# A change to a kernel

A Trainium2 kernel in raw Bass. Each change is traced through the code before it is run; then its result is given, and at the end why.

## The inputs

From the reference program:

~~~python
D_MODEL = 1024
BATCH = 1
SEQ = 512
DEPTH = 2
N_EVEN = (DEPTH + 1) // 2
N_ODD = DEPTH // 2
D_FF = 2816
MIX_WIDTH = D_MODEL
HALF = MIX_WIDTH // 2
CONV_WIDTH = 4
RG_WIDTH = HALF
RG_BLOCKS = 8
RG_BLK = RG_WIDTH // RG_BLOCKS
RG_C = 8.0
ML_HEADS = 4
ML_DH = HALF // ML_HEADS
ML_CHUNK = 64
ML_NORM_EPS = 1e-6
RK_WIDTH = HALF
RK_HEADS = 8
RK_DH = RK_WIDTH // RK_HEADS
RK_DECAY_LORA = 32
RK_A_LORA = 32
RK_G_LORA = 64
RK_NORM_EPS = 64e-5
GLA_HEADS = 4
GLA_DK = 64
GLA_DV = HALF // GLA_HEADS
GLA_GATE_LORA = 16
GLA_TAU = 16.0
GLA_CHUNK = 64
GLA_NORM_EPS = 1e-5
DEEPNORM_ALPHA = (2.0 * DEPTH) ** 0.25
DEEPNORM_BETA = (8.0 * DEPTH) ** -0.25
LN_EPS = 1e-5
EVEN_SIZES = (RG_WIDTH, RG_WIDTH, 2 * HALF, HALF, HALF, 2 * ML_HEADS)
EVEN_IN = sum(EVEN_SIZES)
RK_SIZES = (RK_WIDTH, RK_WIDTH, RK_WIDTH, RK_DECAY_LORA, RK_A_LORA, RK_G_LORA)
RK_IN = sum(RK_SIZES)
GLA_SIZES = (GLA_HEADS * GLA_DK, GLA_HEADS * GLA_DK, HALF, GLA_GATE_LORA, HALF)
GRID_W = 64
NA_KH = 8
def setup_inputs(seed=0):
    out = dict(first_inputs(seed))
    for name, value in second_inputs(seed + 1).items():
        if name != "x":
            out[name + "_2"] = value
    return out
def setup_inputs(seed=0):
    import zlib
    import numpy as np
    out = dict(_drawn_inputs(seed))
    spreads = {}
    factors = {'mem_norm_g_2': 2.716}
    for name, (base, spread) in spreads.items():
        noise = np.random.default_rng([zlib.crc32(name.encode()), seed]).standard_normal(out[name].shape)
        drawn = base * np.exp(spread * noise) if base else spread * noise
        out[name] = __import__('jax').numpy.asarray(drawn.astype(out[name].dtype))
    for name, factor in factors.items():
        out[name] = (out[name] * factor).astype(out[name].dtype)
    return out
~~~

## The kernel

This version passes the check below. Parts that the changes do not touch are left out, as marked.

~~~python
from contextlib import ExitStack, nullcontext
import numpy as np
import concourse.bass as bass
from concourse import mybir
from dataclasses import dataclass
F32 = mybir.dt.float32
F32R = mybir.dt.float32r
ALU = mybir.AluOpType
ACT = mybir.ActivationFunctionType
AX_X = mybir.AxisListType.X
P = 128
S = 512
# ... lines 13 to 35 left out
    def __init__(self, sem, base=PRIME):
        self.sem, self.base = sem, base
    def at(self, n):
        return self.base + n
# ... lines 40 to 62 left out
    at = 0
# ... lines 64 to 114 left out
    at, out = 0, {}
# ... lines 116 to 124 left out
        at = start[name]
# ... lines 126 to 155 left out
    def wait(self, n=None):
# ... lines 157 to 177 left out
def program(nc, t):
# ... lines 179 to 182 left out
    with ctx:
# ... lines 184 to 196 left out
        cols = sb("cols", [P, n_cols])
# ... lines 198 to 202 left out
        bank = [ctx.enter_context(nc.psum_tensor(f"bank{b}", [P, S], F32)) for b in range(8)]
# ... lines 204 to 229 left out
        qk_ready, vt_ready, vt_psum, rows_ready, frame_ready, u_ready = (
            signal(n) for n in ("qk_ready", "vt_ready", "vt_psum", "rows_ready", "frame_ready", "u_ready"))
        score_ready, weight_arg, weight_ready, floor_ready, masked = (
            signal(n) for n in ("score_ready", "weight_arg", "weight_ready", "floor_ready", "masked"))
        attended, h_ready, y_ready, pair_ready = (signal(n) for n in ("attended", "h_ready", "y_ready", "pair_ready"))
# ... lines 235 to 263 left out
        def for_chunks(eng, n, body, unroll=2, peel=2):
            turns = max(0, (n - peel) // unroll)
# ... lines 266 to 269 left out
            else:
                turns = 0
# ... lines 272 to 284 left out
        def linear(pe, out, s, at, kts, hi, lo, first=True, last=True, group=True):
            wh, wl = (w_hi[:, s, :], w_lo[:, s, :]) if isinstance(s, int) else s
            for n, k in enumerate(kts):
# ... lines 288 to 290 left out
                mm = pe.matmul(out, wl[:, w], hi(k), start=False, stop=last and n == len(kts) - 1,
                               skip_group_check=not group)
# ... lines 293 to 298 left out
        with nc.Block() as block:
            @block.sync
            def _(sp):
# ... lines 302 to 310 left out
                sp.dma_start(cols[:, :], t["cols"]).then_inc(loads_done, 16)
# ... lines 312 to 469 left out
        def centre_vector(dve, n, scale, b, before=BEFORE, shift=SHIFT):
# ... lines 471 to 509 left out
        def half_stats(pe, nb, t):
# ... lines 511 to 514 left out
            pe.matmul(b[:, HS:S], const["mean_d"], nb.sq[:, 1, halves[t]], start=False, stop=True,
                      skip_group_check=True).then_inc(half_means[nb.p].sem, 1)
# ... lines 517 to 842 left out
        def even_mixer(l):
            n0 = c_next[0]
            c_next[0] = n0 + EVEN_TILES // 2
            with ExitStack() as scope:
# ... lines 847 to 849 left out
                def at(kb, *shape, rows=P):
                    n = int(np.prod(shape))
                    ap = arena[0:rows, kb * 256:kb * 256 + n]
                    return ap.rearrange("p (a b) -> p a b", b=shape[-1])
                U = at(0, 4, S)
                QK = at(16, 8, S)
                O = at(40, 4, S)
                VT = at(48, S // P, S)
# ... lines 858 to 861 left out
        def even_project(n0, at, U, QK, O, VT, fr, rate, ucol):
# ... lines 863 to 871 left out
            with stage_block(True) as block:
# ... lines 873 to 878 left out
                def _(pe):
# ... lines 880 to 899 left out
                    def turn_u():
                        pe.wait_ge(frame_ready.sem, frame_ready.at(1))
# ... lines 902 to 916 left out
                def _(act):
# ... lines 918 to 933 left out
                    for j in range(n):
                        if j > 1:
                            split(j // 2, j % 2)
                        if j == 0:
                            lam = cols[:, col_at["rg_lambda"]:col_at["rg_lambda"] + 4]
# ... lines 939 to 975 left out
                        elif j == QKK + 1:
                            act.wait_ge(centred.sem, centred.at(1))
                            act.wait_ge(gates_ready.sem, gates_ready.at(16))
                            for st in range(NS):
                                act.wait_ge(vt_psum.sem, vt_psum.at(st + 1))
                                act.activation(VT[:, st, :], bank[4 + st][:, :], ACT.Copy).then_inc(vt_ready.sem, 1)
# ... lines 982 to 998 left out
                def _(dve):
# ... lines 1000 to 1028 left out
                    for j in range(n):
# ... lines 1030 to 1033 left out
                        if j == 1:
                            lam = cols[:, col_at["rg_lambda"]:col_at["rg_lambda"] + 4]
# ... lines 1036 to 1043 left out
                        elif j == RGG:
# ... lines 1045 to 1052 left out
                            dve.tensor_tensor(fr[:, 2, :], rows[:, 0, :], fr[:, 1, :], ALU.subtract).then_inc(frame_ready.sem, 1)
                            dve.wait_ge(frame_ready.sem, frame_ready.at(1))
# ... lines 1055 to 1081 left out
            end_stage(bank_free0=7, bank_free1=6, psum_ready=4, act_chain=4, decay_ready=1, gates_ready=16, inflow_ready=1,
                      y_ready=4, u_ready=4, qk_ready=8, rows_ready=1, frame_ready=1, centred=1, vt_psum=NS + 1, vt_ready=NS,
                      dve_chain=6 * 8 + 3 + 6 + 4 + 8 + 4 * 3, **lead_counts())
        def mlstm(at, U, QK, O, VT, fr, ucol):
            H4, ST = 4, S // P
            scale = float(P) ** -0.5
            W = [at(56 + 8 * m, ST, S) for m in range(2)]
# ... lines 1089 to 1091 left out
            def span(st):
                return slice(st * P, S)
            def score_at(st):
                return bank[min(st, 2)][:, span(st)] if st < 3 else bank[2][:, 0:P]
            with stage_block() as block:
                @block.tensor
                def _(pe):
# ... lines 1099 to 1104 left out
                    def scores(h):
                        pe.wait_ge(inflow_ready.sem, inflow_ready.at(ST * h))
                        for st in range(ST):
                            mm = pe.matmul(score_at(st), QK[:, 4 + h, st * P:(st + 1) * P], QK[:, h, span(st)],
                                           start=True, stop=True)
                        mm.then_inc(score_ready.sem, 1)
                    def sums(h):
                        pe.wait_ge(h_ready.sem, h_ready.at(h))
                        for st in range(ST):
                            pe.wait_ge(masked.sem, masked.at(ST * h + st + 1))
                            pe.matmul(bank[4][:, span(st)], VT[:, st, h * P:(h + 1) * P], W[h % 2][:, st, span(st)],
                                      start=st == 0, stop=st == ST - 1)
                            mm = pe.matmul(bank[5][:, span(st)], const["ones"], W[h % 2][:, st, span(st)],
                                           start=st == 0, stop=st == ST - 1)
                        mm.then_inc(attended.sem, 1)
                    def mean(h):
                        pe.wait_ge(h_ready.sem, h_ready.at(h + 1))
# ... lines 1122 to 1127 left out
                    scores(0)
                    for h in range(H4 + 1):
# ... lines 1130 to 1137 left out
                        if h + 1 < H4:
                            scores(h + 1)
                @block.scalar
                def _(act):
                    def weights(h):
                        act.wait_ge(psum_ready.sem, psum_ready.at(h + 1))
                        act.wait_ge(h_ready.sem, h_ready.at(h - 1))
                        act.activation(EM[:, h % 2, :], bank[7][:, :], ACT.Exp, scale=-1.0).then_inc(floor_ready.sem, 1)
                        act.wait_ge(weight_arg.sem, weight_arg.at(h + 1))
                        for st in range(ST):
# ... lines 1148 to 1185 left out
                def _(dve):
                    ch = Chain(dve, dve_chain)
                    def weight_args(h):
                        dve.wait_ge(psum_ready.sem, psum_ready.at(h + 1))
                        dve.wait_ge(attended.sem, attended.at(h - 1))
                        for st in range(ST):
# ... lines 1192 to 1194 left out
                    def weigh(h):
                        dve.wait_ge(score_ready.sem, score_ready.at(h + 1))
                        dve.wait_ge(weight_ready.sem, weight_ready.at(h + 1))
                        for st in range(ST):
# ... lines 1199 to 1209 left out
                    def divide(h):
                        dve.wait_ge(decay_ready.sem, decay_ready.at(2 * h + 2))
                        dve.wait_ge(rest_ready.sem, rest_ready.at(h - 1))
                        dve.tensor_tensor(H[:, h % 2, :], bank[4][:, :], EM[:, h % 2, :], ALU.mult).then_inc(h_ready.sem, 1)
# ... lines 1214 to 1239 left out
                def _(pool):
                    for h in range(H4 + 1):
                        if h < H4:
                            for st in range(ST):
                                pool.wait_ge(inflow_ready.sem, inflow_ready.at(ST * h + st + 1))
                                d = W[h % 2][:, st, st * P:(st + 1) * P]
                                pool.affine_select(out=d, in_=d, pattern=[[1, P]], compare_op=ALU.is_ge, fill=0.0,
                                                   base=0, channel_multiplier=-1).then_inc(masked.sem, 1)
# ... lines 1248 to 1253 left out
            end_stage(psum_ready=H4, score_ready=H4, weight_arg=H4, weight_ready=H4, inflow_ready=ST * H4, floor_ready=H4,
                      masked=ST * H4, attended=H4, gates_ready=H4, decay_ready=2 * H4, h_ready=H4, mean_ready=H4, centred=H4,
# ... lines 1256 to 1262 left out
                def at(kb, *shape, rows=P):
                    n = int(np.prod(shape))
                    ap = arena[0:rows, int(kb * 256):int(kb * 256) + n]
                    return ap if len(shape) == 1 else ap.rearrange("p (a b) -> p a b", b=shape[1])
# ... lines 1267 to 1274 left out
        def gla(n0, at, RK, one_less, OG, GO, lora, scan_reset):
            n = ODD_TILES // 2
            C, NB, H4 = 64, S // P, 4
            NC = S // C
# ... lines 1279 to 1284 left out
            VT = at(72, NB, S)
            K2T = at(80, 2, S)
            ST = at(84, NC + 1, 2 * P)
# ... lines 1288 to 1294 left out
            with stage_block(True) as block:
# ... lines 1296 to 1306 left out
                def _(pe):
# ... lines 1308 to 1326 left out
                    def turn_k():
                        pe.wait_ge(decay_ready.sem, decay_ready.at(3))
                        pe.wait_ge(vt_ready.sem, vt_ready.at(NB))
                        for b in range(NB):
# ... lines 1331 to 1335 left out
                    def scores(bb):
                        if bb:
                            pe.wait_ge(masked.sem, masked.at(1))
                        for b in (2 * bb, 2 * bb + 1):
                            for h in range(H4):
                                f, k, tok = slice(64 * (h % 2), 64 * (h % 2) + 64), h // 2, slice(b * P, (b + 1) * P)
                                to = 256 * (b % 2) + P * k
                                mm = pe.matmul(bank[6 + h % 2][:, to:to + P], GK[f, k, tok], GQ[f, k, tok],
                                               start=True, stop=True)
                        mm.then_inc(score_ready.sem, 1)
                    def key_values(bb):
                        pe.wait_ge(vt_ready.sem, vt_ready.at(NB + 2))
                        if bb:
                            pe.wait_ge(masked.sem, masked.at(2))
                        for b in (2 * bb, 2 * bb + 1):
                            for c in range(2):
                                tok = slice(C * c, C * c + C)
                                for h in range(H4):
                                    f, k = slice(64 * (h % 2), 64 * (h % 2) + 64), h // 2
                                    src = 256 * (b % 2) + P * k + 64 * (h % 2)
                                    to = 256 * (b % 2) + P * k
                                    mm = pe.matmul(bank[4 + 2 * bb + c][f, to:to + P], K2T[tok, b // 2, src:src + 64],
                                                   VT[tok, b, h * P:(h + 1) * P], start=True, stop=True)
                        mm.then_inc(qk_ready.sem, 1)
                    def two_heads(k):
                        pe.wait_ge(masked.sem, masked.at(2))
                        pe.wait_ge(state_ready.sem, state_ready.at(2 * NC))
                        for h in (2 * k, 2 * k + 1):
                            for b in range(NB):
                                pe.matmul(bank[4 + h][:, b * P:(b + 1) * P], VT[:, b, h * P:(h + 1) * P],
                                          AT[:, b, h * P:(h + 1) * P], start=b == 0, stop=False, skip_group_check=True)
                        for c in range(NC):
                            for r in range(2):
                                f, tok = slice(64 * r, 64 * r + 64), slice(c * C, (c + 1) * C)
                                mm = pe.matmul(bank[4 + 2 * k + r][:, tok], ST[f, c, k * P:(k + 1) * P], GQ[f, k, tok],
                                               start=False, stop=c % 2 == 1, skip_group_check=True)
# ... lines 1372 to 1377 left out
                    for j in range(6, n + 1):
# ... lines 1379 to 1385 left out
                        elif j == 9:
                            turn_k()
                            scores(0)
                        elif j == 10:
                            scores(1)
# ... lines 1391 to 1399 left out
                def _(act):
# ... lines 1401 to 1414 left out
                    def copy_v(b):
                        act.wait_ge(vt_psum.sem, vt_psum.at(b + 1))
                        act.activation(VT[:, b, :], bank[(6, 7, 4, 5)[b]][:, :], ACT.Copy).then_inc(vt_ready.sem, 1)
# ... lines 1418 to 1421 left out
                    for j in range(n):
# ... lines 1423 to 1442 left out
                        elif j == 7:
                            act.wait_ge(frame_ready.sem, frame_ready.at(1))
                            act.activation(E1[:, :, :], CUM[:, :, :], ACT.Exp, scale=tau).then_inc(gates_ready.sem, 1)
                            act.activation(E2[:, :, :], CUM[:, :, :], ACT.Exp, scale=-tau).then_inc(gates_ready.sem, 1)
                            act.activation(dec[:, :, :], CUM[:, :, C - 1::C], ACT.Exp, scale=tau)
                            act.wait_ge(frame_ready.sem, frame_ready.at(2))
                            act.activation(K2[:, :, :], Z[:, :, :], ACT.Exp, scale=tau).then_inc(gates_ready.sem, 1)
                        elif j == 8:
                            for m in range(2):
                                act.wait_ge(vt_psum.sem, vt_psum.at(NB + m + 1))
# ... lines 1453 to 1459 left out
                def _(dve):
                    ch = Chain(dve, dve_chain)
                    split = ahead(split_lo, dve, n0, n, 1)
                    mu = cols[:, col_at["rk_mu"]:col_at["rk_mu"] + 13]
                    ka = cols[:, col_at["rk_k_a"]:col_at["rk_k_a"] + 4]
# ... lines 1465 to 1481 left out
                    def mask_scores(bb):
                        m = mask[:, :].bitcast(mybir.dt.uint32).unsqueeze(1).broadcast_to([P, 2, P])
                        dve.wait_ge(score_ready.sem, score_ready.at(bb + 1))
                        for b in (2 * bb, 2 * bb + 1):
                            for r in range(2):
                                src = bank[6 + r][:, 256 * (b % 2):256 * (b % 2) + 256]
                                ins = dve.copy_predicated(AT[:, b, :].rearrange("p (k r s) -> p k r s", k=2, r=2)[:, :, r, :],
                                                          m, src.rearrange("p (k s) -> p k s", k=2))
                        ins.then_inc(masked.sem, 1)
                    def states(bb):
                        dve.wait_ge(qk_ready.sem, qk_ready.at(bb + 1))
                        for c in range(4 * bb, 4 * bb + 4):
                            if c:
                                dve.wait_ge(state_ready.sem, state_ready.at(2 * c))
                            for k in range(2):
                                src = 256 * (c // 2 % 2) + P * k
                                dve.scalar_tensor_tensor(
                                    out=ST[:, c + 1, k * P:(k + 1) * P], in0=ST[:, c, k * P:(k + 1) * P],
                                    scalar=dec[:, k, c:c + 1], in1=bank[4 + 2 * bb + c % 2][:, src:src + P],
                                    op0=ALU.mult, op1=ALU.add).then_inc(state_ready.sem, 1)
                    for j in range(n):
# ... lines 1503 to 1506 left out
                        if j == 5:
# ... lines 1508 to 1514 left out
                            ins.then_inc(frame_ready.sem, 1)
                            dve.wait_ge(frame_ready.sem, frame_ready.at(1))
                            for k in range(2):
                                cum = CUM[:, k, :].rearrange("p (c s) -> p c s", s=C)
                                ins = dve.tensor_tensor(Z[:, k, :].rearrange("p (c s) -> p c s", s=C),
                                                        cum[:, :, C - 1:C].broadcast_to([P, NC, C]), cum, ALU.subtract)
                            ins.then_inc(frame_ready.sem, 1)
                        elif j == 7:
# ... lines 1523 to 1529 left out
                            dve.wait_ge(vt_psum.sem, vt_psum.at(NB))
                            ch.add(dve.memset(AT[:, :, :], 0.0))
                            ch.add(dve.memset(ST[:, 0, :], 0.0))
                            ch.wait()
                        elif j == 8:
                            mask_scores(0)
                        elif j == 9:
                            mask_scores(1)
# ... lines 1538 to 1544 left out
            end_stage(bank_free0=7, bank_free1=6, product_ready=1, psum_ready=1, vt_psum=NB + 2, decay_ready=3,
                      vt_ready=NB + 2, score_ready=2, qk_ready=2, masked=2, state_ready=2 * NC, attended=H4, act_chain=2,
                      gates_ready=5, frame_ready=2, dve_chain=2 + 13 + 3, **lead_counts())
        def rwkv(at, RK, one_less, OG, GO, lora, reset):
            C, NB, H8 = 32, S // P, 8
            NC = S // C
# ... lines 1551 to 1554 left out
            TT = at(50, C, 32)
            last = at(54, 4, NC)
            masks = at(54.25, 2 * P + C)
            strict, incl, low = masks[:, 0:P], masks[:, P:2 * P], masks[:, 2 * P:2 * P + C]
            rwkv_features(at, RK, one_less, KD, BI, BV, last, masks, kappa, lora, reset)
            rwkv_solve(at, KD, BI, TT, low, OG, GO)
            rwkv_chunks(at, RK, KD, BI, TT, last, strict, incl)
            rwkv_output(at, RK, KD, BV, lora)
        def rwkv_features(at, RK, one_less, KD, BI, BV, last, masks, kappa, lora, reset):
            C = 32
# ... lines 1565 to 1569 left out
            with stage_block() as block:
# ... lines 1571 to 1576 left out
                def _(pe):
                    def low_rank(k):
                        w = slice(k * P, (k + 1) * P)
# ... lines 1580 to 1604 left out
                def _(act):
# ... lines 1606 to 1611 left out
                    def decays(k):
                        cum, cp = CUM[:, k, :], CP[:, k, :]
                        act.wait_ge(frame_ready.sem, frame_ready.at(k + 1))
                        act.wait_ge(r_scaled.sem, r_scaled.at(k - 1))
                        ch.add(act.activation(CE[:, k % 2, :], cum, ACT.Exp, scale=-kappa))
                        ch.add(act.activation(last[:, k, :], cum[:, C - 1::C], ACT.Exp, scale=-kappa))
# ... lines 1618 to 1636 left out
                def _(dve):
                    ch = Chain(dve, dve_chain)
                    def early(k):
# ... lines 1640 to 1649 left out
                        dve.tensor_tensor(CP[:, k, :], CUM[:, k, :], LW[:, k, :], ALU.subtract).then_inc(frame_ready.sem, 1)
# ... lines 1651 to 1659 left out
                    def keys(k):
# ... lines 1661 to 1664 left out
                        dve.tensor_tensor(BI[:, k, :], KD[:, k, :], A[:, k, :], ALU.mult).then_inc(h_ready.sem, 1)
                    def factors(k):
# ... lines 1667 to 1670 left out
                        dve.wait_ge(h_ready.sem, h_ready.at(k + 1))
# ... lines 1672 to 1685 left out
            end_stage(rows_ready=1, gates_ready=4, psum_ready=4, square_ready=4, square_used=4, product_ready=4,
                      attended=4, h_ready=4, scale_ready=8, scaled=4, frame_ready=4, decay_ready=4, r_scaled=4, rest_ready=4, dve_chain=4 * 5, act_chain=4 * 2)
        def rwkv_solve(at, KD, BI, TT, low, OG, GO):
            C, NB, H8 = 32, S // P, 8
            LT = at(72, 32, C)
            LS = at(76, C, C)
            T = at(80, C, C)
            prod = at(84, C * C)
            sq, rs = at(88, 2, S), at(92, 2, S)
            H4 = 4
            with stage_block() as block:
                @block.tensor
                def _(pe):
# ... lines 1699 to 1707 left out
                    for b in range(NB):
                        tok = slice(b * P, (b + 1) * P)
                        pe.wait_ge(masked.sem, masked.at(2 * b - 2))
                        for k in range(4):
                            for r in range(2):
                                f = slice(64 * r, 64 * r + 64)
                                mm = pe.matmul(bank[2 * (b % 2) + r][:, k * P:(k + 1) * P], KD[f, k, tok], BI[f, k, tok],
                                               start=True, stop=True)
                                if k == 3:
                                    mm.then_inc(score_ready.sem, 1)
# ... lines 1718 to 1721 left out
                    pe.wait_ge(masked.sem, masked.at(2 * NB))
                    warm(pe, 0, 27)
                @block.scalar
                def _(act):
# ... lines 1726 to 1737 left out
                    def gain(h):
                        act.wait_ge(y_ready.sem, y_ready.at(h + 1))
                        act.activation(OG[:, h, :], OG[:, h, :], ACT.Copy, scale=col("gla_norm_g", h)).then_inc(h_ready.sem, 1)
                        act.wait_ge(h_ready.sem, h_ready.at(h + 1))
# ... lines 1742 to 1761 left out
                def _(dve):
# ... lines 1763 to 1765 left out
                    ch.add(dve.memset(T[:, :, :].rearrange("p s t -> p (s t)")[:, 0::C + 1], 1.0))
                    for g in range(2 * NB):
                        dve.wait_ge(score_ready.sem, score_ready.at(g + 1))
                        for c in range(4):
                            p = slice(C * c, C * c + C)
                            src = bank[g % 4][p, :].rearrange("p (h s) -> p h s", h=4)[:, :, C * c:C * c + C]
                            ins = dve.tensor_tensor(LT[p, 4 * g:4 * g + 4, :], src,
                                                    low[p, :].unsqueeze(1).broadcast_to([C, 4, C]), ALU.mult)
                        ins.then_inc(masked.sem, 1)
                    dve.wait_ge(masked.sem, masked.at(2 * NB))
                    ch.add(dve.transpose(LS[:, :, :], LT[:, :, :].rearrange("p h s -> p s h")))
                    ch.wait()
                    for i in range(C - 1):
                        rest = C - 1 - i
                        pr = prod[:, 0:(i + 1) * rest].rearrange("p (j s) -> p j s", s=rest)
                        ch.add(dve.tensor_tensor(pr, T[:, 0:i + 1, i:i + 1].broadcast_to([P, i + 1, rest]),
                                                 LS[:, i:i + 1, i + 1:C].broadcast_to([P, i + 1, rest]), ALU.mult))
                        ch.wait()
                        ch.add(dve.tensor_tensor(T[:, 0:i + 1, i + 1:C], T[:, 0:i + 1, i + 1:C], pr, ALU.subtract))
                        ch.wait()
                    dve.transpose(TT[:, :, :], T[:, :, :].rearrange("p s t -> p t s"))
            end_stage(masked=2 * NB, score_ready=2 * NB, dve_chain=3 + 2 * (C - 1), mean_ready=H4, centred=H4,
                      square_ready=H4, square_used=H4, scale_ready=2 * H4, y_ready=H4, h_ready=H4, rounded=H4, rest_ready=H4)
        def rwkv_chunks(at, RK, KD, BI, TT, last, strict, incl):
            C, NB, H8 = 32, S // P, 8
            ident = const["identity"]
            M, A1, A2, BD = (at(56 + 4 * n, H8, P) for n in range(4))
            KDT, VT, BT, KT2, U, U1, SA = (at(72 + 2 * n, S) for n in range(7))
            B2, K2, W1 = (at(86 + 2 * n, 4, P) for n in range(3))
            ST = at(92, 5, 4 * 64)
            DS = at(97, 4 * 64)
# ... lines 1797 to 1816 stand in the diff
                        if 1 <= x <= 2:
                            pe.wait_ge(decay_ready.sem, decay_ready.at(2 * b + x))
                        pe.wait_ge(vt_ready.sem, vt_ready.at(4 * b + x - 1))
# ... lines 1820 to 1830 stand in the diff
                        scores(b, 1)
                        pe.wait_ge(state_ready.sem, state_ready.at(4 * b + 1))
                        scores(b, 2)
                        pe.wait_ge(masked.sem, masked.at(3 * b + 1))
                        pe.wait_ge(vt_ready.sem, vt_ready.at(4 * b + 4))
                        for h in TURNS:
                            mm = pe.matmul(bank[0][:, cells(h)], M[:, h, :], VT[:, cells(h)], start=True, stop=True)
                        mm.then_inc(attended.sem, 1)
                        pe.wait_ge(frame_ready.sem, frame_ready.at(b + 1))
                        for h in TURNS:
                            f, k = heads(h)
                            mm = pe.matmul(bank[1][f, k * P:(k + 1) * P], KDT[:, cells(h)], BD[:, h, :],
                                           start=True, stop=True)
                        mm.then_inc(attended.sem, 1)
                        pe.wait_ge(masked.sem, masked.at(3 * b + 2))
                        pe.wait_ge(u_ready.sem, u_ready.at(3 * b + 1))
                        for h in TURNS:
                            mm = pe.matmul(bank[2][:, cells(h)], BD[:, h, :], U[:, cells(h)], start=True, stop=True)
                        mm.then_inc(attended.sem, 1)
                        pe.wait_ge(u_ready.sem, u_ready.at(3 * b + 3))
                        pe.wait_ge(masked.sem, masked.at(3 * b + 3))
                    def steps(b):
                        for c in range(4):
                            g = 4 * b + c
                            p = slice(C * c, C * c + C)
                            pe.wait_ge(state_ready.sem, state_ready.at(g + 1))
                            for h in TURNS:
                                f, k = heads(h)
                                mm = pe.matmul(bank[3 - 3 * (h // 4)][p, k * 64:k * 64 + 64], W1[f, k, p],
                                               ST[f, g % 5, k * 64:k * 64 + 64], start=True, stop=True)
                            mm.then_inc(qk_ready.sem, 1)
                            for h in TURNS:
                                f, k = heads(h)
                                pe.matmul(bank[4][f, k * 64:k * 64 + 64], KT2[p, cells(h)], VT[p, cells(h)], start=k == 0,
                                          stop=False, skip_group_check=True)
                            pe.wait_ge(h_ready.sem, h_ready.at(g + 1))
                            for h in TURNS:
                                f, k = heads(h)
# ... lines 1869 to 1897 stand in the diff
                    def turned(b, x):
                        out, bk = ((KDT, 6), (BT, 7), (KT2, 6), (VT, 7))[x]
                        act.wait_ge(vt_psum.sem, vt_psum.at(4 * b + x + 1))
                        act.activation(out[:, :], bank[bk][:, :], ACT.Copy).then_inc(vt_ready.sem, 1)
                    def leave(b):
                        for r, bk in ((0, 5), (1, 2)):
                            f = slice(64 * r, 64 * r + 64)
                            ins = act.activation(KD[f, :, b * P:(b + 1) * P],
                                                 bank[bk][f, :].rearrange("p (k t) -> p k t", k=4), ACT.Copy)
                        ins.then_inc(y_ready.sem, 1)
                    for b in range(NB):
                        for x in range(3 if b else 4):
                            turned(b, x)
                        if b:
# ... lines 1912 to 1920 left out
                    act.wait_ge(pair_ready.sem, pair_ready.at(NB))
                    leave(NB - 1)
                @block.gpsimd
                def _(pool):
                    pool.memset(BD[:, :, :], 0.0).then_inc(pool_zero.sem, 1)
                    def ends(b):
                        tok = slice(b * P, (b + 1) * P)
                        if b:
                            pool.wait_ge(vt_psum.sem, vt_psum.at(4 * b - 1))
                        for out, src, off in ((B2, BI, 0), (K2, RK, 4)):
                            for k in range(4):
                                o = out[:, k, :].rearrange("p (c s) -> p c s", s=C)
                                i = src[:, off + k, tok].rearrange("p (c s) -> p c s", s=C)
                                e = last[:, k, 4 * b:4 * b + 4].unsqueeze(2).broadcast_to([P, 4, C])
# ... lines 1935 to 1937 left out
                    for b in range(NB):
                        if b + 1 < NB:
                            ends(b + 1)
                        for c in range(4):
                            g = 4 * b + c
                            pool.wait_ge(state_ready.sem, state_ready.at(g + 1))
                            e = last[:, :, g:g + 1].broadcast_to([P, 4, 64])
                            pool.tensor_tensor(DS[:, :].rearrange("p (k i) -> p k i", k=4),
                                               ST[:, g % 5, :].rearrange("p (k i) -> p k i", k=4), e, ALU.mult)\
                                .then_inc(rest_ready.sem, 1)
                @block.vector
                def _(dve):
                    dve.memset(ST[:, 0, :], 0.0).then_inc(state_ready.sem, 1)
                    dve.wait_ge(pool_zero.sem, pool_zero.at(1))
                    def mask_scores(b, x):
                        out, m = ((M, strict), (A1, incl), (A2, incl))[x]
# ... lines 1954 to 1969 stand in the diff
                        mask_scores(b, 2)
                        dve.wait_ge(u_ready.sem, u_ready.at(3 * b + 3))
                        for c in range(4):
                            g = 4 * b + c
                            p = slice(C * c, C * c + C)
                            dve.wait_ge(qk_ready.sem, qk_ready.at(g + 1))
                            for r in range(2):
                                out, u1 = (a[p, :].rearrange("p (k r i) -> p k r i", k=4, r=2)[:, :, r, :] for a in (SA, U1))
                                ins = dve.scalar_tensor_tensor(
                                    out=out, in0=bank[3 - 3 * r][p, 0:256].rearrange("p (k i) -> p k i", k=4),
                                    scalar=-1.0, in1=u1, op0=ALU.mult, op1=ALU.subtract)
                            ins.then_inc(h_ready.sem, 1)
                            dve.wait_ge(psum_ready.sem, psum_ready.at(g + 1))
# ... lines 1983 to 1988 stand in the diff
                      rest_ready=4 * NB)
        def rwkv_output(at, RK, Y, BV, lora):
            sq, rs = at(56, 4, S), at(64, 4, S)
            with stage_block() as block:
                @block.tensor
                def _(pe):
                    for k in range(4):
                        pe.matmul(bank[4 + k][:, :], const["half_mean"], Y[:, k, :], start=True, stop=True)\
                            .then_inc(mean_ready.sem, 1)
                    for k in range(4):
                        pe.matmul(bank[k][:, :], lora[64:P, k * P:(k + 1) * P], RK[64:P, 12, :], start=True, stop=True)\
                            .then_inc(gates_ready.sem, 1)
                        pe.wait_ge(square_ready.sem, square_ready.at(k + 1))
                        pe.matmul(bank[4 + k][:, :], const["half_mean"], sq[:, k, :], start=True, stop=True)\
# ... lines 2003 to 2102 left out
        def finish_scalar(act, work, n, b, after=0):
# ... lines 2104 to 2107 left out
        def finish_pool(pool, work, after=0):
# ... lines 2109 to 2113 left out
        def finish_tensor(pe, work, after=0):
# ... lines 2115 to 2121 left out
        M = 256
# ... lines 2123 to 2255 left out
        def attend(l, Q, KM, VM, o_hi, o_lo, work, factor):
# ... lines 2257 to 2286 left out
            with ExitStack() as scope:
# ... lines 2288 to 2302 left out
                half = [slice(64 * r, 64 * r + 64) for r in range(2)]
# ... lines 2304 to 2318 left out
                with stage_block() as block:
                    @block.sync
                    def _(sp):
                        def load_bias(p):
# ... lines 2323 to 2325 left out
                            for r in range(2):
                                if p:
                                    sp.wait_ge(score_ready.sem, score_ready.at(2 * unit(p - 1, 1) + r + 1))
# ... lines 2329 to 2352 left out
                    def _(pe):
# ... lines 2354 to 2378 left out
                        def scores(p, d=0):
                            kind, hp, y = pairs_[p]
                            u = unit(p, d)
                            if u:
                                pe.wait_ge(score_ready.sem, score_ready.at(2 * u))
                            for v in range(2):
                                for r in range(2):
                                    f = half[r]
                                    if kind == "d" and not d:
                                        if v:
                                            continue
                                        out, q, k = slice(0, S), Q[f, QB, y::4], Q[f, KB, :]
                                    elif kind == "d":
                                        out, q, k = slice(v * P, (v + 1) * P), Q[f, QB + 1 + v, y::4], Q[f, KB + 1 + v, y::4]
                                    else:
                                        n = 2 * y + v
                                        out, tok = slice(v * 256, (v + 1) * 256), slice(n * P, (n + 1) * P)
                                        if kind == "a":
                                            at = 8 * first_col[n]
                                            q, k = Q[f, QA + hp, tok], Q[f, KA + hp, at:at + 256]
                                        else:
                                            q, k = Q[f, QM + hp, tok], KM[f, hp, :]
                                    mm = pe.matmul(bank[r][:, out], q, k, start=True, stop=True)
                            mm.then_inc(psum_ready.sem, 1)
                        def turn(p):
                            pe.wait_ge(scaled.sem, scaled.at(2 * p + 2))
                            if p:
                                pe.wait_ge(u_ready.sem, u_ready.at(p))
                            else:
                                pe.wait_ge(vt_ready.sem, vt_ready.at(NT))
                            for r in range(2):
                                for j in range(width(p) // P):
                                    out = bank[2 + r][:, j * P:(j + 1) * P] if j < 4 else \
                                        bank[5][:, 256 * r + (j - 4) * P:256 * r + (j - 3) * P]
                                    mm = pe.transpose(out, SC[:, 2 * (p % 2) + r, j * P:(j + 1) * P], ident)
                            mm.then_inc(masked.sem, 1)
                        def values(p):
                            kind, hp, y = pairs_[p]
                            pe.wait_ge(u_ready.sem, u_ready.at(p + 1))
                            pe.wait_ge(o_ready.sem, o_ready.at(p))
                            n = width(p) // P
                            for j in range(n):
                                for r in range(2):
                                    if kind == "d":
                                        v = VB[:, 0, j, half[r]] if j < 4 else VB[:, j - 3, y, half[r]]
                                        out, first, last = slice(0, P), j == 0, j == n - 1
                                    else:
                                        at = 64 * (2 * hp + r)
                                        v = VA[:, 4 * y + j, at:at + 64] if kind == "a" else VM[:, j % 2, at:at + 64]
                                        out, first, last = slice(j // 2 * P, j // 2 * P + P), j % 2 == 0, j % 2 == 1
                                    mm = pe.matmul(bank[4][half[r], out], v, PT[:, 2 * (p % 2) + r, j * P:(j + 1) * P],
                                                   start=first, stop=last, skip_group_check=True)
                            mm.then_inc(attended.sem, 1)
# ... lines 2432 to 2447 left out
                        for n in range(NT):
                            turn_values(n)
                            gate_steps(n, n + 1)
                            if n == 0:
                                scores(0)
                            elif n == 6:
                                scores(0, 1)
                        for p in range(N2 + 1):
                            if p + 1 < N2:
                                scores(p + 1)
                            gate_steps(NT if p == 0 else steps_by(2 * p - 1), steps_by(2 * p))
                            if p + 1 < ND:
                                scores(p + 1, 1)
                            gate_steps(steps_by(2 * p), steps_by(2 * p + 1))
                            if p < N2:
                                turn(p)
                            if p:
                                values(p - 1)
# ... lines 2466 to 2468 left out
                        for j in range(NP):
# ... lines 2470 to 2472 left out
                            if j == 0:
                                for k in range(KT):
                                    pe.wait_ge(split_ready.sem, split_ready.at(k + 1))
                                    for v in range(2):
                                        mm = linear(pe, bank[v][:, :], c % 2, (v * KT + k) * P, [k], hi, lo, first=k == 0,
                                                    last=k == KT - 1)
                                        if k == KT - 1:
                                            mm.then_inc((frame_ready if v == 0 else chunk_used).sem, 1)
# ... lines 2481 to 2483 left out
                            for v in range(2):
                                mm = linear(pe, bank[2 * u + v][:, :], c % 2, v * KT * P, range(KT), hi, lo)
                                mm.then_inc((frame_ready if v == 0 else chunk_used).sem, 1)
                        finish_tensor(pe, work)
                    @block.scalar
                    def _(act):
# ... lines 2490 to 2505 left out
                        def copies(p):
                            act.wait_ge(masked.sem, masked.at(p + 1))
# ... lines 2508 to 2554 left out
                        for j in range(NP):
                            for v in range(2):
                                if v == 0:
                                    act.wait_ge(frame_ready.sem, frame_ready.at(j + 1))
# ... lines 2559 to 2565 left out
                    def _(dve):
                        ch = Chain(dve, dve_chain)
                        def add_bias(p, d=0):
                            u = unit(p, d)
                            dve.wait_ge(psum_ready.sem, psum_ready.at(u + 1))
                            if not d:
                                dve.wait_ge(masked.sem, masked.at(p - 1))
                            at = slice(S, 768) if d else slice(0, S)
                            for r in range(2):
# ... lines 2575 to 2582 left out
                                ins.then_inc(score_ready.sem, 1)
                        def tops(p):
                            n = parts(p)
                            for r in range(2):
                                dve.wait_ge(score_ready.sem, score_ready.at(2 * unit(p, 1) + r + 1))
# ... lines 2588 to 2640 left out
                        def sum_two(n):
                            m = mg[:, n % 2, :]
                            dve.wait_ge(pair_ready.sem, pair_ready.at(n + 1))
                            dve.tensor_tensor(m, m, part[:, n % 2, :], ALU.add).then_inc(h_ready.sem, 1)
                        def join(n):
                            v = n % 2
                            dve.wait_ge(state_ready.sem, state_ready.at(n + 1))
                            dve.wait_ge(h_ready.sem, h_ready.at(n + 1))
# ... lines 2649 to 2693 left out
                end_stage(vt_psum=NT, vt_ready=NT, score_ready=2 * NU, psum_ready=NU, u_ready=N2, masked=N2, attended=N2,
                          top_ready=2 * N2, weight_ready=2 * N2, scaled=2 * N2, y_ready=KT, o_rounded=N2,
                          o_ready=N2, gate_psum=3 * KT // 2, gates_ready=3 * KT, act_ready=KT, branch_ready=NP, rounded=KT,
                          split_ready=KT, frame_ready=NP, pair_ready=KT, state_ready=KT, h_ready=KT, dve_chain=2 * N2, **FINISH)
        def conv_ffn(l, work, post):
# ... lines 2699 to 2701 left out
            with ExitStack() as scope:
# ... lines 2703 to 2707 left out
                def ccol(name, n):
                    at = col_at[name] + n
                    return cols[:, bass.ds(at, 1)]
                with stage_block() as block:
# ... lines 2712 to 2716 left out
                    def _(pe):
# ... lines 2718 to 2723 left out
                        def up(i, u):
                            s, j = (n0 + u) % 2, i * 2 + u
                            pe.wait_ge(lo_ready.sem, j + (PRIME + n0 + 1))
                            pe.wait_ge(frame_ready.sem, frame_ready.at(-1) + j)
# ... lines 2728 to 2748 left out
                    def _(act):
                        split = ahead(split_hi, act, n0, FT, 1)
                        def taps(i, u):
# ... lines 2752 to 2757 left out
                            act.wait_ge(frame_ready.sem, frame_ready.at(1) + j)
# ... lines 2759 to 2785 left out
                    def _(dve):
# ... lines 2787 to 2794 left out
                        def outer(i, u):
# ... lines 2796 to 2809 left out
                            ins.then_inc(frame_ready.sem, 1)
# ... lines 2811 to 2880 left out
        at = 64 * (b % 2)
# ... lines 2882 to 2892 left out
        at = np.broadcast_to(kr - r + 7, seen.shape), np.where(seen, key - col + 15, 0)
# ... lines 2894 to 2932 left out
~~~

## The check

Each version is built for the chip and then run in the instruction-level simulator with its race detector on. The run must end, and the outputs must be finite and agree with the reference within bounds. A version can fail by a data race, a semaphore race, a deadlock, NaN or inf, wrong values, a read of memory that it has not written, or a refusal by the build. The simulator fills memory that was never written with NaN and refuses most reads of bytes that still belong to an earlier tile. The race detector takes semaphore waits and drains, with what follows from them, as order. Queue order serves between TensorE's matmuls and transposes, except in the row-tile case below; on another engine it does not order a compute instruction's write after an earlier compute instruction's read, whatever the distance. It also counts as data races, when nothing orders them, two engines on one PSUM bank and 32-partition quadrant, reads included; two matmuls from different row tiles of one tiling mode into one bank and quadrant; and two Pool instructions in which different Q7 cores both read or both write the same 16 partitions, the cores being counted from each operand's start partition. A wait on an engine's compute instruction covers its earlier compute instructions. Most reads of SBUF or PSUM bytes last written under another tensor's name are refused, padding included.

## Change 1, to the kernel above

~~~diff
--- before.py
+++ after.py
@@ -1797,20 +1797,22 @@
             def heads(h):
                 return slice(64 * (h // 4), 64 * (h // 4) + 64), h % 4
             TURNS = (0, 4, 1, 5, 2, 6, 3, 7)
+            score_banks = ((1, 7), (2, 3), (4, 5))
             def cells(h):
                 at = P * (h % 4) + 64 * (h // 4)
                 return slice(at, at + 64)
             with stage_block() as block:
                 @block.tensor
                 def _(pe):
-                    def scores(b, x):
+                    def scores(b, x, turns=TURNS):
                         tok = slice(b * P, (b + 1) * P)
                         lhs, lk, rhs, rk = ((RK, 4, KD, 0), (BI, 0, RK, 0), (RK, 4, RK, 0))[x]
-                        for h in TURNS:
+                        for h in turns:
                             f, k = heads(h)
-                            mm = pe.matmul(bank[2 * x + h // 4][:, (h % 4) * P:(h % 4) * P + P],
+                            mm = pe.matmul(bank[score_banks[x][h // 4]][:, (h % 4) * P:(h % 4) * P + P],
                                            lhs[f, lk + k, tok], rhs[f, rk + k, tok], start=True, stop=True)
-                        mm.then_inc(score_ready.sem, 1)
+                        if turns[-1] == TURNS[-1]:
+                            mm.then_inc(score_ready.sem, 1)
                     def turn(b, x):
                         tok = slice(b * P, (b + 1) * P)
                         src = (lambda k: KD[:, k, tok], lambda k: B2[:, k, :], lambda k: K2[:, k, :], lambda k: RK[:, 8 + k, tok])[x]
@@ -1820,11 +1822,20 @@
                         for k in range(4):
                             mm = pe.transpose(bank[6 + x % 2][:, k * P:(k + 1) * P], src(k), ident)
                         mm.then_inc(vt_psum.sem, 1)
-                    def before(b):
-                        pe.wait_ge(h_ready.sem, h_ready.at(4 * b))
-                        scores(b, 0)
-                        for x in range(3):
-                            turn(b, x)
+                    def o(b, h, cols):
+                        f, k = heads(h)
+                        return bank[5 - 3 * (h // 4)][f, k * P + cols.start:k * P + cols.stop]
+                    def values(b):
+                        for h in TURNS:
+                            pe.matmul(o(b, h, slice(0, P)), VT[:, cells(h)], A2[:, h, :], start=h % 4 == 0, stop=False,
+                                      skip_group_check=True)
+                    def beside(b, c):
+                        if c == 0:
+                            values(b)
+                        elif b + 1 < NB and c < 3:
+                            scores(b + 1, 0, TURNS[4 * c - 4:4 * c])
+                        elif b + 1 < NB:
+                            turn(b + 1, 0)
                     def front(b):
                         turn(b, 3)
                         pe.wait_ge(y_ready.sem, y_ready.at(b))
@@ -1869,29 +1880,30 @@
                                 mm = pe.matmul(bank[4][f, k * 64:k * 64 + 64], BT[p, cells(h)], SA[p, cells(h)], start=False,
                                                stop=True, skip_group_check=True)
                             mm.then_inc(psum_ready.sem, 1)
+                            beside(b, c)
                     def output(b):
-                        def o(h, cols):
-                            f, k = heads(h)
-                            return bank[5 - 3 * (h // 4)][f, k * P + cols.start:k * P + cols.stop]
                         for h in TURNS:
-                            pe.matmul(o(h, slice(0, P)), VT[:, cells(h)], A2[:, h, :], start=h % 4 == 0, stop=False,
-                                      skip_group_check=True)
-                        for h in TURNS:
-                            pe.matmul(o(h, slice(0, P)), SA[:, cells(h)], A1[:, h, :], start=False, stop=False,
+                            pe.matmul(o(b, h, slice(0, P)), SA[:, cells(h)], A1[:, h, :], start=False, stop=False,
                                       skip_group_check=True)
                         for c in range(4):
                             at_ = b * P + C * c
                             for h in TURNS:
                                 f, k = heads(h)
-                                mm = pe.matmul(o(h, slice(C * c, C * c + C)), ST[f, (4 * b + c) % 5, k * 64:k * 64 + 64],
+                                mm = pe.matmul(o(b, h, slice(C * c, C * c + C)), ST[f, (4 * b + c) % 5, k * 64:k * 64 + 64],
                                                RK[f, k, at_:at_ + C], start=False, stop=c == 3, skip_group_check=True)
                         mm.then_inc(pair_ready.sem, 1)
-                    before(0)
+                    scores(0, 0)
+                    turn(0, 0)
+                    pe.wait_ge(masked.sem, masked.at(1))
+                    turn(0, 1)
+                    turn(0, 2)
                     for b in range(NB):
                         front(b)
                         steps(b)
                         if b + 1 < NB:
-                            before(b + 1)
+                            pe.wait_ge(masked.sem, masked.at(3 * b + 4))
+                            turn(b + 1, 1)
+                            turn(b + 1, 2)
                         output(b)
                 @block.scalar
                 def _(act):
@@ -1954,16 +1966,17 @@
                         dve.wait_ge(score_ready.sem, score_ready.at(3 * b + x + 1))
                         for v in range(2):
                             ins = dve.tensor_tensor(out[:, 4 * v:4 * v + 4, :],
-                                                    bank[2 * x + v][:, :].rearrange("p (h t) -> p h t", h=4),
+                                                    bank[score_banks[x][v]][:, :].rearrange("p (h t) -> p h t", h=4),
                                                     m.unsqueeze(1).broadcast_to([P, 4, P]), ALU.mult)
                         ins.then_inc(masked.sem, 1)
+                    def spread(b, c):
+                        p = slice(C * c, C * c + C)
+                        return dve.tensor_copy(BD[p, :, p], TT[p, :, 8 * b:8 * b + 8].rearrange("p t h -> p h t"))
+                    for c in range(4):
+                        ins = spread(0, c)
+                    ins.then_inc(frame_ready.sem, 1)
+                    mask_scores(0, 0)
                     for b in range(NB):
-                        for c in range(4):
-                            p = slice(C * c, C * c + C)
-                            ins = dve.tensor_copy(BD[p, :, p],
-                                                  TT[p, :, 8 * b:8 * b + 8].rearrange("p t h -> p h t"))
-                        ins.then_inc(frame_ready.sem, 1)
-                        mask_scores(b, 0)
                         if b:
                             dve.wait_ge(pair_ready.sem, pair_ready.at(b))
                         mask_scores(b, 1)
@@ -1983,6 +1996,11 @@
                             dve.wait_ge(rest_ready.sem, rest_ready.at(g + 1))
                             dve.tensor_tensor(ST[:, (g + 1) % 5, :], bank[4][:, 0:256], DS[:, :], ALU.add)\
                                 .then_inc(state_ready.sem, 1)
+                            if b + 1 < NB:
+                                ins = spread(b + 1, c)
+                                if c == 3:
+                                    ins.then_inc(frame_ready.sem, 1)
+                                    mask_scores(b + 1, 0)
             end_stage(y_ready=NB, score_ready=3 * NB, vt_psum=4 * NB, decay_ready=2 * NB, vt_ready=4 * NB,
                       masked=3 * NB, attended=3 * NB, frame_ready=NB, u_ready=3 * NB, state_ready=4 * NB + 1,
                       qk_ready=4 * NB, h_ready=4 * NB, psum_ready=4 * NB, pair_ready=NB, pool_zero=1,
~~~

### Trace

1. The hunks in order.
- `score_banks = ((1, 7), (2, 3), (4, 5))`: scores x=0 move from banks 0,1 to 1,7; x=1 and x=2 keep 2,3 and 4,5.
- `scores` takes a part of `TURNS` and increments `score_ready` only when the part ends in head 7.
- `before` goes, with its `h_ready.at(4 * b)` wait. `o`, `values` and `beside` arrive.
- `beside(b, c)` runs after each step: values (banks 5, 2), two halves of scores(b+1,0), then turn(b+1,0) (bank 6).
- `output` loses the VT·A2 products. The prologue and the tail of the PE loop gain `masked` waits.
- On DVE, `mask_scores` reads the new banks, and `spread` (TT into BD) and `mask_scores(b + 1, 0)` move into the step loop.

2. Score counts. `TURNS` = (0,4,1,5,2,6,3,7). c=1 takes [0:4] = 0,4,1,5, ending in 5, so no increment. c=2 takes [4:8] = 2,6,3,7, ending in 7, so one. The full call also ends in 7. The sequence is 1 (b=0,x=0), 2, 3 in front(0), 4 at c=2 of steps(0), 5, 6 in front(1), and so on up to 3·NB = 12 with NB=4. DVE waits `3 * b + x + 1`, which is 4 for (1,0). At b=3 neither later `beside` branch is taken. All eight heads precede the increment on PE, and matmuls complete in program order by the Trainium skill's TensorE page, so the count covers both halves.

3. Is bank 7 free when scores(b+1,0) writes it at c=1? Its earlier user is turn(b,3), bank 6 + 3%2 = 7, read by ACT in `turned(b, 3)`, which increments `vt_ready` to 4b+4. front(b) waits `vt_ready.at(4 * b + 4)` before the steps, so that read is over. The next writer is turn(b+1,1), and DVE reads the bank in between. `pe.wait_ge(masked.sem, masked.at(3 * b + 4))` stands before that turn, and `masked.at(1)` before turn(0,1). ACT's next read of bank 7 needs `vt_psum` from turn(b+1,1), hence comes after DVE's read too. The bank is never shared.

4. Is bank 1 free? front(b) writes it with KDT·BD. Its reader is in ACT's lines 1912 to 1920, which are left out. PE waits `u_ready.at(3 * b + 3)` before the steps, and each of the three `attended` products has one `u_ready` count; the printed counts fit, though the copy itself is not visible. The next write, in front(b+1), follows `masked.at(3 * b + 4)`, after DVE has read the scores.

5. Row tiles: heads 0-3 use rows 0-63 into bank 1, heads 4-7 rows 64-127 into bank 7. One bank therefore gets one row tile from these scores. The earlier writers of both banks contract over all 128 rows and are separated by the waits above. While the scores run, steps use banks 3, 0 and 4, and values banks 5 and 2: none in common.

6. The removed `h_ready.at(4 * b)` wait guarded bank 0 and, indirectly, bank 3 against DVE's read of the step products. Every step still has `pe.wait_ge(h_ready.sem, h_ready.at(g + 1))`, with 4b+4 at the last one. front(b+1)'s write to bank 3 through scores(b+1,1) and its bank 0 product come later on PE. Nothing lost its guard.

7. values(b) at c=0. It reads VT (`vt_ready.at(4b+4)` waited) and A2 (`masked.at(3b+3)` waited at the end of front). It writes bank 5 on partitions 0-63 and bank 2 on 64-127. Bank 5 was last read by mask_scores(b,2), covered by masked 3b+3. Bank 2 held scores(b,1), then the third attended product, covered by u_ready 3b+3. leave(b-1) is covered by `y_ready.at(b)`. `start=h % 4 == 0` falls on h=0 and h=4, clearing bank 5 quadrants 0,1 and bank 2 quadrants 2,3. No other start touches these until output(b) accumulates, so the sums survive the intervening steps.

8. Transposes. turn(b+1,0) waits `vt_ready.at(4 * b + 3)`: turned(b,2) has emptied bank 6. turn(b+1,1) waits 4b+4, turn(b+1,2) waits 4b+5, so bank 6 is drained again. The `vt_psum` order stays 4b+5, 6, 7, 8.
Does the earlier turned(b+1,0) overwrite KDT too soon? KDT's reader is the second attended product of front(b). turn(b+1,0), whose increment ACT awaits, comes after it in PE order, and a wait on an engine's compute instruction covers its earlier compute instructions. BT and KT2 are still read by steps(b); turns 1 and 2 come after all of steps(b). VT is rewritten only after turn(b+1,3), beyond values and output.

9. BD. spread(b+1,c) writes `BD[p, :, p]`, read by PE in front(b). Before it, DVE passes `qk_ready.at(g + 1)`, an increment PE issues after front(b); so even c=0 is ordered. PE's front(b+1) waits `frame_ready.at(b + 2)`, raised only on the c=3 copy, which covers c=0..2. The total is 1 + 3 = NB. The zero blocks remain from Pool's memset, behind `pool_zero`. The copy has the same operands and partitions as the old one.

10. M. mask_scores(b+1,0) writes M after step 3; M's reader is the first attended product of front(b), ordered by the same qk_ready. A1 and A2 stay behind `pair_ready.at(b)`, and that wait still precedes mask_scores(b,1). `masked` runs 3b+3, then 3b+4, in DVE order, so no count is met by a different increment.

11. Deadlock. After steps(b), PE waits masked 3b+4. DVE needs score_ready 3b+4 (issued at c=2), psum_ready 4b+4 (issued before `beside(b, 3)`) and rest_ready 4b+4, which Pool raises on state_ready 4b+4, set after step c=2. Pool's ends(b+1) needs vt_psum 4b+3, from turn(b,2), already past. turn(b+1,0) needs only an older vt_ready. ACT's leave(b) needs output(b), which follows turns 1 and 2; those need turned(b+1,0), which ACT runs before leave(b). DVE waits pair_ready only after masked 3b+4 is raised. At b=0, masked 1 needs scores(0,0) and pool_zero only. There is no cycle.

12. KD: scores(b+1,0) and turn(b+1,0) read token block b+1, while leave(b) writes block b, after pair_ready. The blocks are disjoint. Names: `o`, `values` and `beside` are defined before use; `score_banks` is visible to both engines; `o(b, h, ...)` ignores b harmlessly.

13. Weighing: no fault appears in the printed lines. The riskiest new access is scores(b+1,0) writing banks 1 and 7 in mid-steps. Bank 7 is closed by `vt_ready.at(4 * b + 4)` and `masked.at(3 * b + 4)`; bank 1 by `u_ready.at(3 * b + 3)`, with ACT's copy among the unseen lines. The forecast is a pass, the remaining doubt lying in those lines.

Verdict before the run: it passes the check (chance of passing: 88 in 100).

### Result

The version passed the check. It also gave the right result on a Trainium2 chip.

## Why change 1 passed

A near version failed with a data race:

~~~text
PsumBankConflict: PSUM bank conflict (core 0): PE WRITE(bank7) and the earlier DVE READ(bank7) both use PSUM bank 7, partitions 0-31, and nothing orders them: the earlier instruction is DVE instruction #789 and engine PE is only synchronized with DVE instructions through #782.
Prior Instruction I-9348 : DVE TensorTensor out=[dt.float32@odd_arena_set+14848:[[25344, 128], [1, 512]]] in=[dt.float32@bank7_set:[[512, 128], [1, 512]], dt.float32@odd_arena_set+13888:[[25344, 128], [0, 4], [1, 128]]] op=AluOpType.mult  update:S[masked]++1
[cut]
~~~

From that version to this one:

~~~diff
--- before.py
+++ after.py
@@ -1894,6 +1894,8 @@
                         mm.then_inc(pair_ready.sem, 1)
                     scores(0, 0)
-                    for x in range(3):
-                        turn(0, x)
+                    turn(0, 0)
+                    pe.wait_ge(masked.sem, masked.at(1))
+                    turn(0, 1)
+                    turn(0, 2)
                     for b in range(NB):
                         front(b)
~~~

The riskiest place is bank 7, which now serves two uses. `score_banks = ((1, 7), (2, 3), (4, 5))` puts heads 4-7 of the x=0 scores there, and `bank[6 + x % 2]` sends transposes 1 and 3 to the same bank. DVE must finish reading the scores before `turn(b, 1)` overwrites them.

For block 0 the line `pe.wait_ge(masked.sem, masked.at(1))` before `turn(0, 1)` ensures this; later blocks use `masked.at(3 * b + 4)`.

The near version lacked the prologue wait and ran `turn(0, x)` for all three x. The message names a DVE read of bank 7 with output at offset 14848 and second input at 13888. M starts at 56·256 = 14336, so 14848 is `M[:, 4:8]`, and 13888 is 54.25·256, the `strict` mask. That is the second half of `mask_scores(b, 0)`, whose increment of `masked` the wait counts. The PE instruction is not named; the differing lines make it likely `turn(0, 1)`.

The rule is in the check and the Trainium skill's PSUM page: two engines must not touch one bank and quadrant unordered. In the kernel before the change the x=0 scores used banks 0 and 1, so these transposes did not meet them.

The trace in hindsight. The forecast was right. Step 3 decided it: it asked when bank 7 is drained in both directions and closed it with `masked.at(3 * b + 4)` and, for the prologue, `masked.at(1)`, the very line the near version lacked. Step 4 rested on left-out lines for ACT's copy of bank 1. Step 11 relied on the unseen ACT lines for the place of `leave(b)` after `turned(b+1,0)`, and step 12 for its wait on `pair_ready`. The pass settles these doubts for the checker; the separate chip run gave the right result.

To carry over. When scores or other results move to a PSUM bank that another product already uses, find the next writer of that bank after each read, in the prologue as well as in the loop, and name the wait that holds it back.
